# Rescheduling the last mLSTM head's finishing work within the neighbourhood-attention softmax pipeline

A Trainium2 kernel in raw Bass, reviewed for correctness before it was run.

## The reference

~~~python
import jax, jax.numpy as jnp
from jax import lax
import numpy as np
D_MODEL = 2048
BATCH = 1
SEQ = 512
DEPTH = 1
GRID_W = 64
CTX_LEN = 256
MLA_HEADS = 6
MLA_NOPE = 128
MLA_ROPE = 64
MLA_V = 128
MLA_Q_LORA = 512
MLA_KV_LORA = 256
ML_HEADS = 4
ML_DH = 192
ML_CHUNK = 64
ML_CONV = 3
NA_HEADS = 4
NA_DH = 128
NA_KR = 8
NA_KC = 16
D_FF = 256 * ((8 * D_MODEL // 3 + 255) // 256)
FFN_CONV = 3
ROPE_BASE = 10000.0
EPS = 1e-6
Q_BLOCK = 128
N_MOD = 6
MLA_W = MLA_HEADS * MLA_V
ML_W = ML_HEADS * ML_DH
NA_W = NA_HEADS * NA_DH
D_MIX = MLA_W + ML_W + NA_W
IN_SIZES = (MLA_Q_LORA, MLA_KV_LORA, MLA_ROPE, ML_W, ML_W, ML_W, ML_W, 2 * ML_HEADS, 2 * ML_HEADS, NA_W, NA_W, NA_W)
D_IN = sum(IN_SIZES)
IN_OFFSETS = tuple(sum(IN_SIZES[:i + 1]) for i in range(len(IN_SIZES) - 1))
kernel_name = 'hybrid_mla_mlstm_natten_convffn_dit'
def rmsnorm(x, g):
    xf = x.astype(jnp.float32)
    y = xf * lax.rsqrt(jnp.mean(xf * xf, axis=-1, keepdims=True) + EPS)
    return (y * g.astype(jnp.float32)).astype(x.dtype)
def dwconv(x, w, b):
    k = w.shape[0]
    pad = k // 2
    y = lax.conv_general_dilated(x, w[:, None, :].astype(x.dtype), (1,), [(pad, pad)],
                                 dimension_numbers=('NWC', 'WIO', 'NWC'), feature_group_count=x.shape[-1])
    return y + b
def axial_rope(n_tokens, dim):
    t = jnp.arange(n_tokens)
    row = (t // GRID_W).astype(jnp.float32)
    col = (t % GRID_W).astype(jnp.float32)
    n_freq = dim // 4
    inv = ROPE_BASE ** (-jnp.arange(n_freq, dtype=jnp.float32) / n_freq)
    ang = jnp.concatenate([row[:, None] * inv, col[:, None] * inv], axis=-1)
    return jnp.cos(ang), jnp.sin(ang)
def apply_rope(x, cos, sin):
    xp = x.astype(jnp.float32).reshape(x.shape[:-1] + (x.shape[-1] // 2, 2))
    x1, x2 = xp[..., 0], xp[..., 1]
    y = jnp.stack([x1 * cos - x2 * sin, x1 * sin + x2 * cos], axis=-1)
    return y.reshape(x.shape).astype(x.dtype)
def ada_mod(cond, w, b):
    return jnp.split(jax.nn.silu(cond) @ w + b, N_MOD, axis=-1)
def block_attention(q, k, v, scale):
    B, S, H, dq = q.shape
    dv = v.shape[-1]
    nb = S // Q_BLOCK
    qb = jnp.moveaxis(q.reshape(B, nb, Q_BLOCK, H, dq), 1, 0)
    def attend(qi):
        s = jnp.einsum('bqhd,bkhd->bhqk', qi, k).astype(jnp.float32) * scale
        p = jax.nn.softmax(s, axis=-1).astype(v.dtype)
        return jnp.einsum('bhqk,bkhd->bqhd', p, v)
    o = lax.map(attend, qb)
    return jnp.moveaxis(o, 0, 1).reshape(B, S, H * dv)
def mla_qkv(q_lat_in, kv_lat_in, k_rope_in, q_norm, kv_norm, w_uq, w_uk, w_uv, rope):
    B, S, _ = q_lat_in.shape
    q = (rmsnorm(q_lat_in, q_norm) @ w_uq).reshape(B, S, MLA_HEADS, MLA_NOPE + MLA_ROPE)
    c_kv = rmsnorm(kv_lat_in, kv_norm)
    k_nope = (c_kv @ w_uk).reshape(B, S, MLA_HEADS, MLA_NOPE)
    v = (c_kv @ w_uv).reshape(B, S, MLA_HEADS, MLA_V)
    q_nope, q_rope = q[..., :MLA_NOPE], q[..., MLA_NOPE:]
    k_rope = k_rope_in
    if rope is not None:
        cos, sin = rope
        q_rope = apply_rope(q_rope, cos[:, None, :], sin[:, None, :])
        k_rope = apply_rope(k_rope, cos, sin)
    k_rope = jnp.broadcast_to(k_rope[:, :, None, :], (B, S, MLA_HEADS, MLA_ROPE))
    return (jnp.concatenate([q_nope, q_rope], axis=-1), jnp.concatenate([k_nope, k_rope], axis=-1), v)
def mlstm_prepare(q_in, k_in, v_in, o_in, i_in, f_in, conv_w, conv_b, i_bias, f_bias):
    B, S, _ = q_in.shape
    qk = jax.nn.silu(dwconv(jnp.concatenate([q_in, k_in], axis=-1), conv_w, conv_b))
    def heads(a):
        return a.reshape(B, S, ML_HEADS, ML_DH).transpose(0, 2, 1, 3).astype(jnp.float32)
    def gates(a, bias):
        return (a.reshape(B, S, 2, ML_HEADS) + bias).astype(jnp.float32).transpose(2, 0, 3, 1)
    q = heads(qk[..., :ML_W])
    k = heads(qk[..., ML_W:]) * (ML_DH ** -0.5)
    v = heads(v_in)
    log_i = gates(i_in, i_bias)
    log_f = jax.nn.log_sigmoid(gates(f_in, f_bias))
    o = jax.nn.sigmoid(o_in)
    return q, k, v, log_i, log_f, o
def mlstm_scan(q, k, v, log_i, log_f, state):
    B, H, S, d = q.shape
    L = ML_CHUNK
    nc = S // L
    def chunks(a):
        return jnp.moveaxis(a.reshape((B, H, nc, L) + a.shape[3:]), 2, 0)
    lower = jnp.tril(jnp.ones((L, L), dtype=bool))
    def step(carry, inp):
        C, n, m = carry
        qc, kc, vc, li, lf = inp
        b = jnp.cumsum(lf, axis=-1)
        dmat = jnp.where(lower, b[..., :, None] - b[..., None, :] + li[..., None, :], -jnp.inf)
        g = b + m[..., None]
        m_t = jnp.maximum(g, dmat.max(axis=-1))
        w_loc = jnp.exp(dmat - m_t[..., None])
        w_st = jnp.exp(g - m_t)
        a = jnp.einsum('bhtd,bhsd->bhts', qc, kc) * w_loc
        num = w_st[..., None] * jnp.einsum('bhvd,bhtd->bhtv', C, qc) + jnp.einsum('bhts,bhsv->bhtv', a, vc)
        den = w_st * jnp.einsum('bhd,bhtd->bht', n, qc) + a.sum(axis=-1)
        h = num / jnp.maximum(jnp.abs(den), jnp.exp(-m_t))[..., None]
        b_end = b[..., -1]
        e_log = b_end[..., None] - b + li
        m_new = jnp.maximum(b_end + m, e_log.max(axis=-1))
        decay = jnp.exp(b_end + m - m_new)
        e = jnp.exp(e_log - m_new[..., None])
        C_new = decay[..., None, None] * C + jnp.einsum('bhs,bhsv,bhsd->bhvd', e, vc, kc)
        n_new = decay[..., None] * n + jnp.einsum('bhs,bhsd->bhd', e, kc)
        return (C_new, n_new, m_new), h
    state, h = lax.scan(step, state, (chunks(q), chunks(k), chunks(v), chunks(log_i), chunks(log_f)))
    return state, jnp.moveaxis(h, 0, 2).reshape(B, H, S, d)
def mlstm_bidirectional(ctx_in, lat_in):
    qc, kc, vc, lic, lfc, oc = ctx_in
    ql, kl, vl, lil, lfl, ol = lat_in
    B, H, _, d = ql.shape
    h_ctx = jnp.zeros_like(qc)
    h_lat = jnp.zeros_like(ql)
    for direction in range(2):
        if direction == 1:
            flip = lambda a: jnp.flip(a, axis=2)
        else:
            flip = lambda a: a
        init = (jnp.zeros((B, H, d, d), jnp.float32), jnp.zeros((B, H, d), jnp.float32), jnp.zeros((B, H), jnp.float32))
        st_ctx, hc = mlstm_scan(flip(qc), flip(kc), flip(vc), flip(lic[direction]), flip(lfc[direction]), init)
        _, hl = mlstm_scan(flip(ql), flip(kl), flip(vl), flip(lil[direction]), flip(lfl[direction]), st_ctx)
        h_ctx = h_ctx + flip(hc)
        h_lat = h_lat + flip(hl)
    def merge(h, o):
        return (h.transpose(0, 2, 1, 3).reshape(o.shape) * o).astype(o.dtype)
    return merge(h_ctx, oc), merge(h_lat, ol)
def neighbourhood_attention(q, k, v, k_ctx, v_ctx, rpb):
    B, S, H, d = q.shape
    rows = S // GRID_W
    kr = min(NA_KR, rows)
    kc = NA_KC
    scale = d ** -0.5
    qg = q.reshape(B, rows, GRID_W, H, d)
    kg = k.reshape(B, rows, GRID_W, H, d)
    vg = v.reshape(B, rows, GRID_W, H, d)
    cols = jnp.arange(GRID_W)
    col_idx = jnp.clip(cols - kc // 2, 0, GRID_W - kc)[:, None] + jnp.arange(kc)[None, :]
    dc = col_idx - cols[:, None] + (NA_KC - 1)
    n_loc = kr * kc
    def one_row(r):
        r0 = jnp.clip(r - kr // 2, 0, rows - kr)
        kn = lax.dynamic_slice_in_dim(kg, r0, kr, axis=1)[:, :, col_idx]
        vn = lax.dynamic_slice_in_dim(vg, r0, kr, axis=1)[:, :, col_idx]
        qr = lax.dynamic_index_in_dim(qg, r, axis=1, keepdims=False)
        dr = r0 + jnp.arange(kr) - r + (NA_KR - 1)
        bias = rpb[:, dr[None, :, None], dc[:, None, :]].astype(jnp.float32)
        s_loc = jnp.einsum('bqhd,brqchd->bhqrc', qr, kn).astype(jnp.float32) * scale + bias
        s_ctx = jnp.einsum('bqhd,bkhd->bhqk', qr, k_ctx).astype(jnp.float32) * scale
        s = jnp.concatenate([s_loc.reshape(B, H, GRID_W, n_loc), s_ctx], axis=-1)
        p = jax.nn.softmax(s, axis=-1).astype(v.dtype)
        p_loc = p[..., :n_loc].reshape(B, H, GRID_W, kr, kc)
        return (jnp.einsum('bhqrc,brqchd->bqhd', p_loc, vn)
                + jnp.einsum('bhqk,bkhd->bqhd', p[..., n_loc:], v_ctx))
    o = lax.map(one_row, jnp.arange(rows))
    return jnp.moveaxis(o, 0, 1).reshape(B, S, H * d)
def token_mixers(hn_ctx, hn_lat, w_in, mla_q_norm, mla_kv_norm, mla_w_uq, mla_w_uk, mla_w_uv,
                 ml_conv_w, ml_conv_b, ml_i_bias, ml_f_bias, na_rpb, w_out, rope, need_ctx_out):
    pc = jnp.split(hn_ctx @ w_in, IN_OFFSETS, axis=-1)
    pl = jnp.split(hn_lat @ w_in, IN_OFFSETS, axis=-1)
    mq_c, mk_c, mv_c = mla_qkv(pc[0], pc[1], pc[2], mla_q_norm, mla_kv_norm, mla_w_uq, mla_w_uk, mla_w_uv, None)
    mq_l, mk_l, mv_l = mla_qkv(pl[0], pl[1], pl[2], mla_q_norm, mla_kv_norm, mla_w_uq, mla_w_uk, mla_w_uv, rope)
    mla_scale = (MLA_NOPE + MLA_ROPE) ** -0.5
    mla_lat = block_attention(mq_l, jnp.concatenate([mk_c, mk_l], axis=1), jnp.concatenate([mv_c, mv_l], axis=1), mla_scale)
    ml_ctx, ml_lat = mlstm_bidirectional(
        mlstm_prepare(pc[3], pc[4], pc[5], pc[6], pc[7], pc[8], ml_conv_w, ml_conv_b, ml_i_bias, ml_f_bias),
        mlstm_prepare(pl[3], pl[4], pl[5], pl[6], pl[7], pl[8], ml_conv_w, ml_conv_b, ml_i_bias, ml_f_bias))
    def na_heads(a):
        return a.reshape(a.shape[0], a.shape[1], NA_HEADS, NA_DH)
    nq_c, nk_c, nv_c = na_heads(pc[9]), na_heads(pc[10]), na_heads(pc[11])
    na_lat = neighbourhood_attention(na_heads(pl[9]), na_heads(pl[10]), na_heads(pl[11]), nk_c, nv_c, na_rpb)
    out_lat = jnp.concatenate([mla_lat, ml_lat, na_lat], axis=-1) @ w_out
    if not need_ctx_out:
        return None, out_lat
    mla_ctx = block_attention(mq_c, mk_c, mv_c, mla_scale)
    na_ctx = block_attention(nq_c, nk_c, nv_c, NA_DH ** -0.5)
    out_ctx = jnp.concatenate([mla_ctx, ml_ctx, na_ctx], axis=-1) @ w_out
    return out_ctx, out_lat
def conv_ffn(hn, w_up, conv_w, conv_b, w_down):
    u = dwconv(hn @ w_up, conv_w, conv_b)
    gate, val = jnp.split(u, 2, axis=-1)
    return (jax.nn.silu(gate) * val) @ w_down
def setup_inputs(seed: int = 0) -> dict:
    key = jax.random.key(seed)
    ks = jax.random.split(key, 25)
    f32 = jnp.float32
    L = DEPTH
    def nrm(i, shape, scale):
        return jax.random.normal(ks[i], shape, f32) * scale
    return {
        'x': nrm(0, (BATCH, SEQ, D_MODEL), 1.0),
        'c': nrm(1, (BATCH, D_MODEL), 1.0),
        'ctx': nrm(2, (BATCH, CTX_LEN, D_MODEL), 1.0),
        'c_ctx': nrm(3, (D_MODEL,), 1.0),
        'ada_w': nrm(4, (L, D_MODEL, N_MOD * D_MODEL), 0.5 * D_MODEL ** -0.5),
        'ada_b': nrm(5, (L, N_MOD * D_MODEL), 0.02),
        'norm1_g': 1.0 + nrm(6, (L, D_MODEL), 0.02),
        'norm2_g': 1.0 + nrm(7, (L, D_MODEL), 0.02),
        'w_in': nrm(8, (L, D_MODEL, D_IN), D_MODEL ** -0.5),
        'mla_q_norm': 1.0 + nrm(9, (L, MLA_Q_LORA), 0.02),
        'mla_kv_norm': 1.0 + nrm(10, (L, MLA_KV_LORA), 0.02),
        'mla_w_uq': nrm(11, (L, MLA_Q_LORA, MLA_HEADS * (MLA_NOPE + MLA_ROPE)), MLA_Q_LORA ** -0.5),
        'mla_w_uk': nrm(12, (L, MLA_KV_LORA, MLA_HEADS * MLA_NOPE), MLA_KV_LORA ** -0.5),
        'mla_w_uv': nrm(13, (L, MLA_KV_LORA, MLA_HEADS * MLA_V), MLA_KV_LORA ** -0.5),
        'ml_conv_w': nrm(14, (L, ML_CONV, 2 * ML_W), ML_CONV ** -0.5),
        'ml_conv_b': nrm(15, (L, 2 * ML_W), 0.02),
        'ml_i_bias': nrm(16, (L, 2, ML_HEADS), 0.1),
        'ml_f_bias': jnp.linspace(3.0, 6.0, ML_HEADS, dtype=f32) + nrm(17, (L, 2, ML_HEADS), 0.1),
        'na_rpb': nrm(18, (L, NA_HEADS, 2 * NA_KR - 1, 2 * NA_KC - 1), 0.1),
        'w_out': nrm(19, (L, D_MIX, D_MODEL), D_MIX ** -0.5),
        'ffn_w_up': nrm(20, (L, D_MODEL, 2 * D_FF), D_MODEL ** -0.5),
        'ffn_conv_w': nrm(21, (L, FFN_CONV, 2 * D_FF), FFN_CONV ** -0.5),
        'ffn_conv_b': nrm(22, (L, 2 * D_FF), 0.02),
        'ffn_w_down': nrm(23, (L, D_FF, D_MODEL), D_FF ** -0.5),
        'final_norm_g': 1.0 + nrm(24, (D_MODEL,), 0.02),
    }
def reference(x, c, ctx, c_ctx, ada_w, ada_b, norm1_g, norm2_g, w_in, mla_q_norm, mla_kv_norm,
              mla_w_uq, mla_w_uk, mla_w_uv, ml_conv_w, ml_conv_b, ml_i_bias, ml_f_bias, na_rpb, w_out,
              ffn_w_up, ffn_conv_w, ffn_conv_b, ffn_w_down, final_norm_g):
    rope = axial_rope(x.shape[1], MLA_ROPE)
    h = x
    hc = ctx
    for l in range(DEPTH):
        last = l == DEPTH - 1
        sh1, sc1, g1, sh2, sc2, g2 = ada_mod(c[:, None, :], ada_w[l], ada_b[l])
        sh1c, sc1c, g1c, sh2c, sc2c, g2c = ada_mod(c_ctx[None, :], ada_w[l], ada_b[l])
        hn_lat = rmsnorm(h, norm1_g[l]) * (1.0 + sc1) + sh1
        hn_ctx = rmsnorm(hc, norm1_g[l]) * (1.0 + sc1c) + sh1c
        mix_ctx, mix_lat = token_mixers(hn_ctx, hn_lat, w_in[l], mla_q_norm[l], mla_kv_norm[l], mla_w_uq[l],
                                        mla_w_uk[l], mla_w_uv[l], ml_conv_w[l], ml_conv_b[l], ml_i_bias[l],
                                        ml_f_bias[l], na_rpb[l], w_out[l], rope, not last)
        h = h + g1 * mix_lat
        h = h + g2 * conv_ffn(rmsnorm(h, norm2_g[l]) * (1.0 + sc2) + sh2,
                              ffn_w_up[l], ffn_conv_w[l], ffn_conv_b[l], ffn_w_down[l])
        if not last:
            hc = hc + g1c * mix_ctx
            hc = hc + g2c * conv_ffn(rmsnorm(hc, norm2_g[l]) * (1.0 + sc2c) + sh2c,
                                     ffn_w_up[l], ffn_conv_w[l], ffn_conv_b[l], ffn_w_down[l])
    return rmsnorm(h, final_norm_g)
_drawn_inputs = setup_inputs
def setup_inputs(seed=0):
    import zlib
    import numpy as np
    out = dict(_drawn_inputs(seed))
    spreads = {}
    factors = {'ctx': 3.367,
     'ada_b': 2.983,
     'norm1_g': 8.0,
     'norm2_g': 8.0,
     'mla_q_norm': 8.0,
     'mla_kv_norm': 8.0,
     'mla_w_uq': 3.843,
     'mla_w_uk': 4.146,
     'ml_conv_w': 2.955,
     'ml_conv_b': 64.0,
     'ml_i_bias': 28.896,
     'na_rpb': 8.0,
     'ffn_conv_b': 8.0,
     'final_norm_g': 8.212}
    for name, (base, spread) in spreads.items():
        noise = np.random.default_rng([zlib.crc32(name.encode()), seed]).standard_normal(out[name].shape)
        drawn = base * np.exp(spread * noise) if base else spread * noise
        out[name] = __import__('jax').numpy.asarray(drawn.astype(out[name].dtype))
    for name, factor in factors.items():
        out[name] = (out[name] * factor).astype(out[name].dtype)
    return out
~~~

## The kernel before

This version passed the check below.

Parts that the change does not touch are left out, as marked.

~~~python
from contextlib import ExitStack
import concourse.bass as bass
from concourse import mybir
F32 = mybir.dt.float32
F32R = mybir.dt.float32r
ACT = mybir.ActivationFunctionType
ALU = mybir.AluOpType
AX_X = mybir.AxisListType.X
P = 128
DM, SEQ, CTX = 2048, 512, 256
TOK = SEQ + CTX
KT = DM // P
GRID_W = 64
ROWS = SEQ // GRID_W
MLA_H, NOPE, ROPE, MLA_V, Q_LORA, KV_LORA = 6, 128, 64, 128, 512, 256
ML_H, ML_D = 4, 192
ML_W = ML_H * ML_D
HALF = ML_D // 2
NA_H, NA_D, NA_KR, NA_KC = 4, 128, 8, 16
NA_W = NA_H * NA_D
DFF = 256 * ((8 * DM // 3 + 255) // 256)
FT = DFF // P
GROUPS = 4
GT = FT // GROUPS
MLA_SCALE = float(NOPE + ROPE) ** -0.5
NA_SCALE = float(NA_D) ** -0.5
ML_SCALE = float(ML_D) ** -0.5
EPS = 1e-6
NEG = -1e30
QT = SEQ // P
KEYT = TOK // P
RPB_W = 128
RPB_C0 = GRID_W - 1 - (NA_KC - 1)
SLAB_R = 2 * ROWS - 2
OFF = [0]
for _n in (Q_LORA, KV_LORA, ROPE, ML_W, ML_W, ML_W, ML_W, 2 * ML_H, 2 * ML_H, NA_W, NA_W, NA_W):
    OFF.append(OFF[-1] + _n)
O_QL, O_KV, O_KR, O_MQ, O_MK, O_MV, O_MO, O_I, O_F, O_NQ, O_NK, O_NV = OFF[:-1]
def _tiles(at, width):
    return [at + P * n for n in range(width // P)]
BOTH = _tiles(O_KV, KV_LORA) + [None] + _tiles(O_NK, NA_W) + _tiles(O_MK, ML_W) + _tiles(O_MV, ML_W) + _tiles(O_NV, NA_W)
LAT = _tiles(O_QL, Q_LORA) + _tiles(O_MQ, ML_W) + _tiles(O_MO, ML_W) + _tiles(O_NQ, NA_W)
IN_TILES = BOTH + LAT
NB, NI = len(BOTH), len(IN_TILES)
NFB = 4
FIRST = BOTH[:NFB] + LAT[:1]
LATER = BOTH[NFB:] + LAT[1:]
CONV = _tiles(O_MQ, ML_W) + _tiles(O_MK, ML_W)
VALS = _tiles(O_MV, ML_W) + _tiles(O_NV, NA_W)
V_COLS = P * len(VALS)
# ... lines 51 to 56 left out
KINDS = [kind_of(col) for col in LATER]
CONVS = [u for u, kind in enumerate(KINDS) if kind == "conv"]
VU = [u for u, kind in enumerate(KINDS) if kind == "value"]
def row_of(col):
    return P * IN_TILES.index(col)
R_KR = P * IN_TILES.index(None)
R_GATE = R_KR + ROPE
# ... lines 64 to 74 left out
GROUND = 210688
RING_F = 98304
T_W0 = 48768
T_X = 142976
QG_AT = 139264
SUMS_AT = 137216
def build_program(nc, A, out):
    outer = ExitStack()
    with outer:
        def sb(name, shape, dt=F32, ctx=outer):
            return ctx.enter_context(nc.sbuf_tensor(name, shape, dt))
        def ps(name, shape, ctx):
            return ctx.enter_context(nc.psum_tensor(name, shape, F32))
        def sem(name):
            return outer.enter_context(nc.semaphore(name))
        proj = nc.dram_tensor("proj", [NI * P, TOK], F32, kind="Internal").ap()
        mix = nc.dram_tensor("mix", [DM, SEQ], F32, kind="Internal").ap()
        vtok = nc.dram_tensor("vtok", [TOK, V_COLS], F32, kind="Internal").ap()
# ... lines 93 to 117 left out
        def front_sem(name):
            spent.append(front.enter_context(nc.semaphore(name)))
# ... lines 120 to 123 left out
def stage_front(nc, A, sb, ps, sem, pool_sem, proj, vtok, ones, eps, mod, bias_ada, g1col, g2col, gfcol, sc_ffn, lat):
    HB = KT // 2
    RING = 6
    NF = NFB + 1
    ORDER = (0, 2, 1, 3, 4)
    ends = []
    with ExitStack() as ctx:
# ... lines 131 to 205 left out
        REST = NI - NF
        PAIRS = REST // 2
        MID = (NB - NFB) // 2
# ... lines 209 to 644 left out
SM_AT = 58368
ML_AT = 99840
RING_AT = ML_AT + 81920
WORK_AT = 47360
ARENA = 203776
NSM_AT = 80128
LOADED = (MLA_H * MLA_V + ML_W) // P
LOW_EARLY = 6
SLOTS_R = 5
ORDER_R = (4, 5, 0, 1, 2, 3)
def stage_mix(nc, A, sb, ps, sem, proj, vtok, mix, ones, eps, front, spent, ends, lat, early):
    rrow = nc.dram_tensor("rrow", [2 * ML_H, KEYT, SEQ], F32, kind="Internal").ap()
    em = nc.dram_tensor("em", [2 * ML_H, SEQ], F32, kind="Internal").ap()
    with ExitStack() as ctx:
# ... lines 659 to 662 left out
        arena = Arena(nc, nc.sbuf_base - ARENA, ARENA)
        ml = dict(q=arena.at("l_q", [HALF, 2 * ML_H, SEQ], ML_AT),
                  k=arena.at("l_k", [HALF, 2 * ML_H, TOK], ML_AT + 16384),
                  og=arena.at("l_o", [HALF, 2 * ML_H, SEQ], ML_AT + 40960),
                  v=arena.at("l_v", [P, KEYT, 2 * ML_H, P], ML_AT + 57344),
                  causal=arena.at("l_causal", [P, 2, P], RING_AT + 4096 * SLOTS_R),
                  pick=arena.at("l_pick", [P, P], RING_AT + 4096 * SLOTS_R + 1024),
# ... lines 670 to 677 left out
def stage_mla(nc, A, arena, ps, sem, proj, ones, eps, ident, rqs, rows_st, front, spent, ends, ml, lat):
# ... lines 679 to 681 left out
    QK, KK = Q_LORA // P, KV_LORA // P
    HD = NOPE + ROPE
    PAIR = MLA_H // 2
# ... lines 685 to 699 left out
    R = arena.at("l_r_rows", [36, KEYT, SEQ], 178816)
# ... lines 701 to 731 left out
    JOBS = [("qn", h) for h in range(MLA_H)] + [("qr", i) for i in range(PAIR)] + \
           [("kn", h) for h in range(MLA_H)] + [("v", n) for n in range(KEYT)]
    with ExitStack() as c2:
# ... lines 735 to 737 left out
        with nc.Block() as block:
            @block.sync
            def _(sp):
                sp.wait_ge(gb_ok, 1)
                for d in range(2):
                    sp.dma_start(gb[32 * d:32 * d + 4, 0:1], A["i_bias"][d:d + 1, :].rearrange("o h -> h o")).then_inc(ld_gb, 16)
                    sp.dma_start(gb[32 * d:32 * d + 4, 1:2], A["f_bias"][d:d + 1, :].rearrange("o h -> h o")).then_inc(ld_gb, 16)
                pairs = proj[R_KR:R_KR + ROPE, :].rearrange("(f two) t -> two f t", two=2)
                for n in range(2):
                    for m in range(4):
# ... lines 748 to 866 left out
                                            ALU.mult).then_inc(ev[j % 2], 1)
                    dve.wait_ge(rp, 4 + 2 * i)
                    dve.wait_ge(ev[j % 2], j // 2 + 1)
                    nc.vector.tensor_tensor(q_r[:, i, :], q_r[:, i, :], t1[:, 0:SEQ], ALU.add).then_inc(rp, 1)
                    dve.wait_ge(rp, 5 + 2 * i)
                for src, dst in ((L, LS), (GI, IS)):
                    nc.vector.tensor_copy(dst[0:4, 0:CTX], src[0:4, SEQ:TOK])
                    nc.vector.tensor_copy(dst[0:4, CTX:TOK], src[0:4, 0:SEQ])
                    nc.vector.tensor_copy(dst[32:36, 0:CTX], src[32:36, SEQ:TOK][:, ::-1])
                    then(nc.vector.tensor_copy(dst[32:36, CTX:TOK], src[32:36, 0:SEQ][:, ::-1]))
                then(nc.vector.memset(E, 1.0))
                then(nc.vector.memset(E[:, 0:TOK:P], 0.0))
                nc.vector.tensor_tensor_scan(M, LS, IS, 0.0, ALU.add, ALU.max).then_inc(m_ok, 1)
                then(nc.vector.tensor_tensor_scan(B, E, LS, 0.0, ALU.mult, ALU.add))
                for t in range(1, KEYT):
                    then(nc.vector.tensor_scalar(base[:, t, 0:t], base[:, t - 1, 0:t], B[:, t * P - 1:t * P], None, ALU.add))
                then(nc.vector.tensor_tensor(IS, IS, B, ALU.subtract))
                nc.vector.tensor_copy(cnat[0:4, 0:SEQ], IS[0:4, CTX:TOK]).then_inc(c_ok, 1)
                nc.vector.tensor_copy(cnat[0:4, SEQ:TOK], IS[0:4, 0:CTX]).then_inc(c_ok, 1)
                nc.vector.tensor_copy(cnat[32:36, 0:SEQ], IS[32:36, CTX:TOK][:, ::-1]).then_inc(c_ok, 1)
                nc.vector.tensor_copy(cnat[32:36, SEQ:TOK], IS[32:36, 0:CTX][:, ::-1]).then_inc(c_ok, 1)
                dve.wait_ge(m_ok, 1)
                then(nc.vector.tensor_tensor(B, B, M, ALU.subtract))
                T0 = CTX // P
                for st in range(KEYT):
                    early = st + T0 if st < QT else st - QT
                    nc.vector.tensor_tensor(
                        R[0:4, st, :].rearrange("r (t c) -> r t c", c=P), B[0:4, CTX:TOK].rearrange("r (t c) -> r t c", c=P),
                        base[0:4, T0:KEYT, early:early + 1].to_broadcast([4, QT, P]), ALU.add).then_inc(r_ok, 1)
                    late = KEYT - 1 - st
                    nc.vector.tensor_tensor(
                        R[32:36, st, :].rearrange("r (t c) -> r t c", c=P),
                        B[32:36, CTX:TOK].rearrange("r (t c) -> r t c", c=P)[:, ::-1, ::-1],
                        base[32:36, T0:KEYT, late:late + 1][:, ::-1, :].to_broadcast([4, QT, P]), ALU.add).then_inc(r_ok, 1)
                dve.wait_ge(ct, 1)
                nc.vector.tensor_copy(ccol[:, :, :].rearrange("p k r -> p (k r)"), c_ps[:, 0:KEYT * 36]).then_inc(ce, 1)
                dve.wait_ge(ce, 1)
            @block.tensor
            def _(pe):
                for j, (kind, n) in enumerate(JOBS):
                    if j == 2:
                        pe.wait_ge(qs_ok, QK - 1)
                        for t in range(QT):
                            mm = nc.tensor.matmul(sum_ps[0][:, t:t + 1], sums[:, t * P:(t + 1) * P], ones[:, 0:1],
                                                  start=True, stop=True, skip_group_check=True)
                        mm.then_inc(ss_ok, 1)
                        pe.wait_ge(kv_ok, 1)
                        nc.tensor.matmul(sum_ps[1][:, 0:SEQ], ones[:, :], sqk[:, 0, 0:SEQ], start=True, stop=True)
                        nc.tensor.matmul(sum_ps[1][:, SEQ:TOK], ones[:, :], sqk[:, 0, SEQ:TOK], start=True, stop=True
                                         ).then_inc(ss_ok, 1)
                    if j >= 2:
                        pe.wait_ge(ev[j % 2], j // 2)
                    if j == 0:
                        pe.wait_ge(w_ld, 16)
                    if kind == "qr" and n == 0:
                        pe.wait_ge(wr_ok, 4 * QK)
                    if kind == "kn" and n == 0:
                        pe.wait_ge(wkv_ld, 32)
                        pe.wait_ge(nk_ok, KK)
                    for k in range(QK if kind[0] == "q" else KK):
                        if j == 0:
                            pe.wait_ge(qg_ok, k + 1)
                        if kind == "qn":
                            mm = nc.tensor.matmul(pj[j % 2][:, 0:SEQ], wq[:, k, n * HD:n * HD + NOPE], qg[:, k, :],
                                                  start=(k == 0), stop=(k == QK - 1))
                        elif kind == "qr":
                            for m in range(2):
                                mm = nc.tensor.matmul(pj[j % 2][:, 512 * m:512 * m + SEQ],
                                                      wr[m][:, k, 2 * n:2 * n + 2, :].rearrange("p a b -> p (a b)"),
                                                      qg[:, k, :], start=(k == 0), stop=(k == QK - 1))
                        elif kind == "kn":
                            for a, b in ((0, SEQ), (SEQ, TOK)):
                                mm = nc.tensor.matmul(pj[j % 2][:, a:b], wk[:, k, n * NOPE:(n + 1) * NOPE],
                                                      kl[:, k, a:b], start=(k == 0), stop=(k == KK - 1))
                        else:
                            half = MLA_H * MLA_V // 2
                            for m in range(2):
                                mm = nc.tensor.matmul(pj[j % 2][:, 512 * m:512 * m + half], kl[:, k, n * P:(n + 1) * P],
                                                      wv[:, k, m * half:(m + 1) * half],
                                                      start=(k == 0), stop=(k == KK - 1))
                    mm.then_inc(up, 1)
                    if (kind, n) == ("v", KEYT - 3):
                        pe.wait_ge(c_ok, 4)
                        for st in range(KEYT):
                            mm = nc.tensor.transpose(c_ps[:, st * 36:(st + 1) * 36], cnat[:, st * P:(st + 1) * P],
                                                     ident[0:36, 0:36])
                        mm.then_inc(ct, 1)
        front.close()
    return q_n, q_r, k_n, k_r, v
def stage_heads(nc, A, arena, ps, sem, proj, vtok, mix, ident, rqs, rows_st, mla, ml, na, early):
    with ExitStack() as ctx:
        banks = ps("m_banks", [P, 8, SEQ], ctx)
        def bank(a, n=1):
            return banks[:, a:a + n, :].rearrange("p a t -> p (a t)")
        q_n, q_r, k_n, k_r, v = mla
        def mla_score(mm, s, h, t):
            half = slice(ROPE * (h % 2), ROPE * (h % 2) + ROPE)
            for a, b in ((0, SEQ), (SEQ, TOK)):
                mm(s[:, a:b], q_n[:, h, t * P:(t + 1) * P], k_n[:, h, a:b], start=True, stop=False)
                last = mm(s[:, a:b], q_r[half, h // 2, t * P:(t + 1) * P], k_r[half, a:b], start=False, stop=True)
            return last
        def na_score(mm, s, h, t):
            for a, b in ((0, SEQ), (SEQ, TOK)):
                last = mm(s[:, a:b], na["q"][:, h, t * P:(t + 1) * P], na["k"][:, h, a:b], start=True, stop=True)
            return last
        def na_bias(h, t):
            return na["slab"][:, h, 2 * t:2 * t + ROWS, :].rearrange("p r c -> p (r c)")[:, ::-1]
        x_hi, x_lo, x_raw = early["x_hi"], early["x_lo"], early["x_raw"]
        w_hi, w_lo, w_raw = early["w_hi"], early["w_lo"], early["raw"]
        ml_ld = sem("l_operands_loaded")
        na_ld = sem("n2_loaded")
        nb_ld = sem("n2_bias_loaded")
        bb = sem("n2_bias_masked")
        mix_ld = [sem(f"o_mix_loaded{n}") for n in range(2)]
        one = softmax(nc, arena, SM_AT, sem, "a", MLA_H, mla_score, v, lambda t: rqs[:, t:t + 1], None, ident, 2,
                      [bank(0, 2), bank(2, 2)], bank(4, 2), bank(6))
        two = mlstm(nc, arena, sem, ml, bank)
        three = softmax(nc, arena, NSM_AT, sem, "c", NA_H, na_score, na["v"], NA_SCALE, na_bias, ident, 3,
                        [bank(0, 2), bank(3, 2)], bank(5, 2), bank(2))
        with nc.Block() as block:
            @block.sync
            def _(sp):
                sp.wait_ge(rows_st, 64)
                for dst, at, w in ((ml["q"], O_MQ, SEQ), (ml["k"], O_MK, TOK), (ml["og"], O_MO, SEQ)):
                    r = row_of(at)
                    sp.dma_start(dst[:, :, :], proj[r:r + ML_W, 0:w].rearrange("(a p) t -> p a t", p=HALF)).then_inc(ml_ld, 16)
                for kt in range(KEYT):
                    sp.dma_start(ml["v"][:, kt, :, 0:HALF], vtok[kt * P:(kt + 1) * P, 0:ML_W].rearrange("p (a c) -> p a c", c=HALF)
                                 ).then_inc(ml_ld, 16)
                sp.dma_start(ml["causal"][:, :, :], A["causal"]).then_inc(two.c_ld, 16)
                sp.dma_start(ml["pick"][:, :], A["pick"]).then_inc(two.c_ld, 16)
                for n in range(SLOTS_R):
                    two.load_rows(sp, n)
                sp.wait_ge(one.o_ok, MLA_H)
                sp.wait_ge(one.oe_ok, MLA_H)
                two.load_floors(sp)
                parts = [(na["q"][:, :, :], proj[row_of(O_NQ):row_of(O_NQ) + NA_W, 0:SEQ].rearrange("(a p) t -> p a t", p=P), na_ld)]
                parts += [(na["k"][:, 2 * n:2 * n + 2, :], proj[row_of(O_NK) + 2 * n * P:row_of(O_NK) + (2 * n + 2) * P, :].rearrange(
                    "(a p) t -> p a t", p=P), na_ld) for n in range(2)]
                parts += [(na["v"][:, 2 * n:2 * n + 2, :], vtok.rearrange("(k p) c -> p k c", p=P)[:, 2 * n:2 * n + 2, ML_W:V_COLS],
                           na_ld) for n in range(3)]
                parts.append((na["win"][:, :], A["window"], nb_ld))
                for h in range(NA_H):
                    for r in range(2):
                        src = bass.AP(A["rpb"].tensor, (h * 2 * ROWS + 1 + r) * RPB_W + 1,
                                      [[1, GRID_W], [RPB_W, SLAB_R], [1, GRID_W]])
                        parts.append((na["slab"][GRID_W * r:GRID_W * (r + 1), h, :, :], src, nb_ld))
                for n in range(SLOTS_R, two.UNITS):
                    two.load_rows(sp, n)
                    if n % KEYT == 4 and n // KEYT >= 2:
                        two.put(sp, n // KEYT - 2, mix)
                    if n >= SLOTS_R + 1:
                        for dst, src, s in parts[2 * (n - SLOTS_R - 1):2 * (n - SLOTS_R)]:
                            sp.dma_start(dst, src).then_inc(s, 16)
                two.put(sp, ML_H - 2, mix)
                two.put(sp, ML_H - 1, mix)
                sp.dma_start(w_raw[:, :, :], A["w_out"][0:1, :, :, :].rearrange("o p k m -> (o p) k m")).then_inc(early["w_ld"], 16)
                sp.wait_ge(one.stored[0], 16 * (MLA_H // 2))
                sp.wait_ge(one.stored[1], 16 * (MLA_H // 2))
                rows = mix.rearrange("(k p) t -> p k t", p=P)
                half = MLA_H * MLA_V // P
                sp.dma_start(x_raw[:, 0:half, :], rows[:, 0:half, :]).then_inc(mix_ld[0], 16)
                sp.wait_ge(two.stored, 16 * ML_H)
                sp.dma_start(x_raw[:, half:LOADED, :], rows[:, half:LOADED, :]).then_inc(mix_ld[1], 16)
            @block.tensor
            def _(pe):
                def to_mlstm(u):
                    if u == 0:
                        pe.wait_ge(ml_ld, 16 * (3 + KEYT))
                        pe.wait_ge(one.e_ok, one.UNITS)
                    two.score(pe, u)
                one.tensor(pe, to_mlstm)
                pe.wait_ge(one.oe_ok, MLA_H)
                two.tensor(pe)
                def after(u):
                    if u in (3, 4):
                        two.spread(pe, ML_H - 1, u - 3)
                def ready(u):
                    if u == 0:
                        pe.wait_ge(na_ld, 16 * 6)
                    if u == 1:
                        pe.wait_ge(two.oe_ok, 4 * ML_H)
                three.tensor(pe, None, after, ready)
            @block.vector
            def _(dve):
                one.vector(dve)
                two.vector(dve)
                dve.wait_ge(bb, NA_H)
                def after(u):
                    two.finish(dve, u)
                    if u == 11:
                        dve.wait_ge(early["hi_ok"], 1)
                        nc.vector.tensor_tensor(w_lo[:, :, :], w_raw[:, :, :], w_hi[:, :, :].bitcast(F32),
                                                ALU.subtract).then_inc(early["lo_ok"], 1)
                    if u >= 12:
                        for k in range(2 * (u - 12), min(2 * (u - 12) + 2, LOW_EARLY)):
                            dve.wait_ge(early["mh_ok"], k + 1)
                            nc.vector.tensor_tensor(x_lo[:, k, :], x_raw[:, k, :], x_hi[:, k, :].bitcast(F32),
                                                    ALU.subtract).then_inc(early["ml_ok"], 1)
                def head_low(h):
                    nc.vector.tensor_tensor(x_lo[:, LOADED + h, :], bank(2), x_hi[:, LOADED + h, :].bitcast(F32),
                                            ALU.subtract).then_inc(three.ol_ok, 1)
                three.vector(dve, after, head_low)
            @block.gpsimd
            def _(pool):
                one.gpsimd(pool)
                pool.wait_ge(one.o_ok, MLA_H)
                pool.wait_ge(one.oe_ok, MLA_H)
                def slab():
                    pool.wait_ge(nb_ld, 16 * (2 * NA_H + 1))
                    for a in range(NA_H):
                        nc.gpsimd.tensor_tensor(na["slab"][:, a, :, :], na["slab"][:, a, :, :],
                                                na["win"][:, :].unsqueeze(1).to_broadcast([P, SLAB_R, GRID_W]),
                                                ALU.add).then_inc(bb, 1)
                two.gpsimd(pool, slab)
                def after(u):
                    if u == 5:
                        two.added(pool, ML_H - 1)
                        two.gated(pool, ML_H - 1)
                three.gpsimd(pool, after)
            @block.scalar
            def _(act):
                def head_out(h):
                    if h >= 2:
                        act.wait_ge(one.stored[h % 2], 16 * (h // 2))
                    nc.scalar.activation(one.o[h % 2][:, :], bank(6), ACT.Copy).then_inc(one.oe_ok, 1)
                    act.wait_ge(one.oe_ok, h + 1)
                    act.dma_start(mix[h * P:(h + 1) * P, :], one.o[h % 2][:, :]).then_inc(one.stored[h % 2], 16)
                def drain(u):
                    two.weights(act, u)
                one.scalar(act, head_out, drain)
                two.scalar(act)
                for n in range(2):
                    act.wait_ge(one.stored[n], 16 * (MLA_H // 2))
                def head_high(h):
                    if h == 0:
                        act.wait_ge(two.hg_ok, 2 * ML_H)
                    nc.scalar.activation(x_hi[:, LOADED + h, :], bank(2), ACT.Copy).then_inc(three.oe_ok, 1)
                def after(u):
                    if u == 10:
                        act.wait_ge(early["w_ld"], 16)
                        nc.scalar.activation(w_hi[:, :, :], w_raw[:, :, :], ACT.Copy).then_inc(early["hi_ok"], 1)
                    if u >= 11:
                        for k in range(3 * (u - 11), min(3 * (u - 11) + 3, LOADED)):
                            if k == 0:
                                act.wait_ge(mix_ld[0], 16)
                            if k == MLA_H:
                                act.wait_ge(mix_ld[1], 16)
                            nc.scalar.activation(x_hi[:, k, :], x_raw[:, k, :], ACT.Copy).then_inc(early["mh_ok"], 1)
                three.scalar(act, head_high, None, after)
class Engines:
    pass
def softmax(nc, arena, at, sem, tag, heads, score, v, scale, bias, ident, lag, s_ps, t_ps, o_ps):
    D = P
    UNITS = heads * QT
    pr = [arena.at(f"{tag}_prob{n}", [P, TOK], at + 3072 * n) for n in range(lag)]
    at += 3072 * lag
    pn = [arena.at(f"{tag}_normed{n}", [P, TOK], at + 3072 * n) for n in range(lag)]
    at += 3072 * lag
    pT = [arena.at(f"{tag}_probT{n}", [P, KEYT, SEQ], at + 12288 * n) for n in range(2)]
    at += 24576
    mx, nm, rsum, rinv = (arena.at(f"{tag}_{n}", [P, UNITS], at + 96 * i) for i, n in enumerate(("max", "negmax", "sum", "inv")))
    at += 384
    sc = [arena.at(f"{tag}_score{n}", [P, TOK], at + 3072 * n) for n in range(2)] if bias else None
    f = Engines()
    f.UNITS = UNITS
    f.o = None if bias else [arena.at(f"{tag}_out{n}", [P, SEQ], at + 2048 * n) for n in range(2)]
    s_ok = sem(f"{tag}_scored")
    b_ok = sem(f"{tag}_biased")
    mx_ok = sem(f"{tag}_max_done")
    nm_ok = sem(f"{tag}_negmax_done")
    e_ok = f.e_ok = sem(f"{tag}_exp_done")
    r_ok = sem(f"{tag}_inv_done")
    n_ok = sem(f"{tag}_normed")
    t_ok = sem(f"{tag}_turned")
    ta_ok = sem(f"{tag}_turned_read_act")
    tv_ok = sem(f"{tag}_turned_read_dve")
    o_ok = f.o_ok = sem(f"{tag}_head_done")
    oe_ok = f.oe_ok = sem(f"{tag}_head_read")
    ol_ok = f.ol_ok = sem(f"{tag}_head_low") if bias else None
    f.stored = None if bias else [sem(f"{tag}_stored{n}") for n in range(2)]
    def tensor(pe, drain=None, after=None, ready=None):
        def values(h):
            pe.wait_ge(ta_ok, QT * (h + 1))
            pe.wait_ge(tv_ok, QT * (h + 1))
            if h >= 1:
                pe.wait_ge(ol_ok if bias else oe_ok, h)
            for k in range(KEYT):
                mm = nc.tensor.matmul(o_ps, v[:, k, h * D:(h + 1) * D], pT[h % 2][:, k, :],
                                      start=(k == 0), stop=(k == KEYT - 1))
            mm.then_inc(o_ok, 1)
        for u in range(UNITS + lag):
            if u < UNITS:
                if u >= 2:
                    pe.wait_ge(b_ok if bias else e_ok, u - 1)
                if ready:
                    ready(u)
                score(nc.tensor.matmul, s_ps[u % 2], u // QT, u % QT).then_inc(s_ok, 1)
                if after:
                    after(u)
            elif drain:
                drain(u - UNITS)
            if u >= lag:
                w = u - lag
                pe.wait_ge(n_ok, w + 1)
                if w >= 1:
                    pe.wait_ge(ta_ok, w)
                    pe.wait_ge(tv_ok, w)
                for k in range(KEYT):
                    mm = nc.tensor.transpose(t_ps[:, k * P:(k + 1) * P], pn[w % lag][:, k * P:(k + 1) * P], ident[:, :])
                mm.then_inc(t_ok, 1)
                if w % QT == 0 and w >= QT:
                    values(w // QT - 1)
        values(heads - 1)
    def vector(dve, after=None, head_low=None):
        def turned(w):
            h, t = w // QT, w % QT
            dve.wait_ge(t_ok, w + 1)
            if h >= 2:
                dve.wait_ge(o_ok, h - 1)
            nc.vector.tensor_copy(pT[h % 2][:, 4:KEYT, t * P:(t + 1) * P],
                                  t_ps[:, 4 * P:KEYT * P].rearrange("p (k q) -> p k q", q=P)).then_inc(tv_ok, 1)
        def inverse(u):
            dve.wait_ge(e_ok, u + 1)
            nc.vector.reciprocal(rinv[:, u:u + 1], rsum[:, u:u + 1]).then_inc(r_ok, 1)
        def low(h):
            dve.wait_ge(oe_ok, h + 1)
            head_low(h)
        for u in range(UNITS + lag):
            if u < UNITS:
                dve.wait_ge(s_ok, u + 1)
                if bias:
                    if u >= 2:
                        dve.wait_ge(e_ok, u - 1)
                    nc.vector.scalar_tensor_tensor(sc[u % 2][:, 0:SEQ], s_ps[u % 2][:, 0:SEQ], scale,
                                                   bias(u // QT, u % QT), ALU.mult, ALU.add).then_inc(mx_ok, 1)
                    nc.vector.tensor_scalar(sc[u % 2][:, SEQ:TOK], s_ps[u % 2][:, SEQ:TOK], scale, None,
                                            ALU.mult).then_inc(b_ok, 1)
                    dve.wait_ge(mx_ok, u + 1)
                    dve.wait_ge(b_ok, u + 1)
                    nc.vector.tensor_reduce(nm[:, u:u + 1], sc[u % 2][:, :], AX_X, ALU.max,
                                            negate=True).then_inc(nm_ok, 1)
                else:
                    nc.vector.tensor_reduce(mx[:, u:u + 1], s_ps[u % 2][:, 0:TOK], AX_X, ALU.max).then_inc(mx_ok, 1)
                    dve.wait_ge(mx_ok, u + 1)
                    nc.vector.tensor_scalar(nm[:, u:u + 1], mx[:, u:u + 1], scale(u % QT), -1.0, ALU.mult,
                                            ALU.mult).then_inc(nm_ok, 1)
                if after:
                    after(u)
            if lag == 3 and 1 <= u <= UNITS:
                inverse(u - 1)
            if u >= lag:
                w = u - lag
                turned(w)
                if head_low and w % QT == 1 and w > QT:
                    low(w // QT - 1)
            if lag == 2 and u < UNITS:
                inverse(u)
        if head_low:
            low(heads - 1)
    def gpsimd(pool, after=None):
        for u in range(UNITS):
            pool.wait_ge(r_ok, u + 1)
            if u >= lag:
                pool.wait_ge(t_ok, u - lag + 1)
            nc.gpsimd.tensor_scalar(pn[u % lag][:, :], pr[u % lag][:, :], rinv[:, u:u + 1], None, ALU.mult).then_inc(n_ok, 1)
            if after:
                after(u)
    def scalar(act, head_out, drain=None, after=None):
        def turned(w):
            h, t = w // QT, w % QT
            act.wait_ge(t_ok, w + 1)
            if h >= 2:
                act.wait_ge(o_ok, h - 1)
            nc.scalar.activation(pT[h % 2][:, 0:4, t * P:(t + 1) * P],
                                 t_ps[:, 0:4 * P].rearrange("p (k q) -> p k q", q=P), ACT.Copy).then_inc(ta_ok, 1)
        def out(h):
            act.wait_ge(o_ok, h + 1)
            head_out(h)
        def turn_and_out(u):
            turned(u - lag)
            if (u - lag) % QT == 1 and u - lag > QT:
                out((u - lag) // QT - 1)
        for u in range(UNITS + lag):
            if lag == 3 and u >= lag:
                turn_and_out(u)
            if u < UNITS:
                act.wait_ge(nm_ok, u + 1)
                if u >= lag:
                    act.wait_ge(n_ok, u - lag + 1)
                src, k = (sc[u % 2][:, :], 1.0) if bias else (s_ps[u % 2][:, 0:TOK], scale(u % QT))
                nc.scalar.activation(pr[u % lag][:, :], src, ACT.Exp, bias=nm[:, u:u + 1], scale=k,
# ... lines 1259 to 1268 left out
def mlstm(nc, arena, sem, ml, bank):
    ORDER = ORDER_R
    UNITS = ML_H * KEYT
    SLOTS = SLOTS_R
    AHEAD = 3
# ... lines 1274 to 1276 left out
    dinv = arena.at("g_dinv", [P, 2, SEQ], WORK_AT + 8192)
    emb = arena.at("g_em", [P, 2 * ML_H, SEQ], WORK_AT + 12288)
    ho = arena.at("g_head", [HALF, 2, SEQ], WORK_AT + 28672)
    DEN = slice(HALF, P)
# ... lines 1281 to 1304 left out
    def load_rows(sp, n):
# ... lines 1306 to 1309 left out
        for d in (1, 0):
            w = SEQ if st >= QT else lat_widths(st)[1 - d]
            t0 = st * P if st < QT and d == 0 else 0
            src = bass.AP(rrow.tensor, ((ML_H * d + h) * KEYT + st) * SEQ + t0, [[0, P], [1, w]])
            sp.dma_start(ring[s][:, at:at + w], src).then_inc(r_ld[s], 16)
            at += w
    def load_floors(sp):
        sp.dma_start(emb[DEN, :, :], bass.AP(em.tensor, 0, [[0, P - HALF], [SEQ, 2 * ML_H], [1, SEQ]])).then_inc(e_ld, 16)
    def put(sp, h, mix):
        sp.wait_ge(hg_ok, 2 * (h + 1))
# ... lines 1320 to 1331 left out
    def gpsimd(pool, extra):
# ... lines 1333 to 1340 left out
        for i in range(2, KEYT):
            mask(i)
        for h in range(1, ML_H + 1):
            for i in range(2, KEYT):
                if h < ML_H:
                    mask(h * KEYT + i)
                if h >= 2 and i == 2:
# ... lines 1348 to 1381 left out
    def floors(dve, h):
# ... lines 1383 to 1385 left out
        for d in range(2):
            dve.wait_ge(oe_ok, 4 * h + 2 * d + 1)
            if h >= 1:
                dve.wait_ge(bc_ok, 2 * (h - 1) + d + 1)
            nc.vector.scalar_tensor_tensor(dinv[DEN, d, :], num[DEN, 2 * d, :], -1.0, emb[DEN, ML_H * d + h, :],
                                           ALU.mult, ALU.max).then_inc(d_ok, 1)
        for d in range(2):
# ... lines 1393 to 1403 left out
    def vector(dve):
# ... lines 1405 to 1417 left out
        for n in range(UNITS):
            products(n)
            h, i = n // KEYT - 1, n % KEYT
            if h >= 0:
# ... lines 1422 to 1425 left out
                elif i < 5:
                    scaled(dve, h, i - 3)
    def finish(dve, u):
        h = ML_H - 1
        if u == 0:
            floors(dve, h)
# ... lines 1432 to 1437 left out
    def score(pe, n):
# ... lines 1439 to 1444 left out
        mm.then_inc(s_ok, 1)
    def spread(pe, h, d):
        pe.wait_ge(i_ok, 2 * h + d + 1)
        if 2 * h + d >= 1:
            pe.wait_ge(h_ok, 4 * h + 2 * d)
        nc.tensor.matmul(b_ps, pick[:, :], dinv[:, d, :], start=True, stop=True).then_inc(bc_ok, 1)
    def tensor(pe):
# ... lines 1452 to 1469 left out
        for n in range(UNITS):
# ... lines 1471 to 1474 left out
            if h >= 0 and i in (2, 3):
                spread(pe, h, i - 2)
    f.load_rows, f.load_floors, f.put, f.weights, f.finish = load_rows, load_floors, put, weights, finish
    f.added, f.gated = added, gated
    f.score, f.spread = score, spread
    f.tensor, f.vector, f.gpsimd, f.scalar = tensor, vector, gpsimd, scalar
    return f
def stage_tail(nc, A, out, ground, ps, sem, ones, eps, mod, sc_ffn, gfcol, early):
    PLAIN = 4
    PAIRS = FT - PLAIN
    HK = KT // 2
    D0 = KT + 2 * PLAIN
    ud = nc.dram_tensor("u_spill", [FT, P, SEQ], F32, kind="Internal").ap()
    hd = nc.dram_tensor("h_spill", [P, KT, SEQ], F32, kind="Internal").ap()
    with ExitStack() as ctx:
# ... lines 1490 to 1564 left out
        HALF_T = SEQ // 2
        EARLY, LATE = slice(0, HALF_T), slice(HALF_T, SEQ)
        SUM_AT = 4
# ... lines 1568 to 1571 left out
        SLOT = (0, 1, 2, 3, 0, 1, 2)
        FIRST_ORDER, ORDER = (0, 1, 2, 3, 4, 5, 6), (3, 0, 1, 2, 4, 5, 6)
# ... lines 1574 to 2378 left out
def layouts(x, c, ctx, c_ctx, ada_w, ada_b, norm1_g, norm2_g, w_in, mla_q_norm, mla_kv_norm,
# ... lines 2380 to 2386 left out
    def at(col):
        if col is None:
            part = np.concatenate([w_in[0][:, O_KR:O_KR + ROPE], w_in[0][:, O_I:O_I + 4 * ML_H]], axis=1)
            return np.concatenate([part, np.zeros((DM, P - part.shape[1]), part.dtype)], axis=1)
        return w_in[0][:, col:col + P]
# ... lines 2392 to 2438 left out
def kernel(**inputs):
# ... lines 2440 to 2444 left out
    A = {n: nc.dram_tensor(f"in_{n}", v.shape, mybir.dt.from_np(v.dtype), kind="ExternalInput").ap()
         for n, v in arrays.items()}
    out = nc.dram_tensor("out_T", (DM, SEQ), F32, kind="ExternalOutput").ap()
# ... lines 2448 to 2451 left out
~~~

## The change

The last mLSTM head has no later mLSTM head to hide behind, so its floors, reciprocal, broadcast, scaling, addition and gating are interleaved with the units of the neighbourhood-attention softmax. The change moves this work four units later: VectorE's `finish`, TensorE's `spread`, and the `added` and `gated` steps on GpSimd all shift by four. The first units of the new softmax then fill their pipeline without competing work, and the mLSTM tail runs once that pipeline is in steady state.

~~~diff
--- before.py
+++ after.py
@@ -1038,10 +1038,10 @@
                 one.tensor(pe, to_mlstm)
                 pe.wait_ge(one.oe_ok, MLA_H)
                 two.tensor(pe)
                 def after(u):
-                    if u in (3, 4):
-                        two.spread(pe, ML_H - 1, u - 3)
+                    if u in (7, 8):
+                        two.spread(pe, ML_H - 1, u - 7)
                 def ready(u):
                     if u == 0:
                         pe.wait_ge(na_ld, 16 * 6)
                     if u == 1:
@@ -1052,9 +1052,10 @@
                 one.vector(dve)
                 two.vector(dve)
                 dve.wait_ge(bb, NA_H)
                 def after(u):
-                    two.finish(dve, u)
+                    if u >= 4:
+                        two.finish(dve, u - 4)
                     if u == 11:
                         dve.wait_ge(early["hi_ok"], 1)
                         nc.vector.tensor_tensor(w_lo[:, :, :], w_raw[:, :, :], w_hi[:, :, :].bitcast(F32),
                                                 ALU.subtract).then_inc(early["lo_ok"], 1)
@@ -1079,9 +1080,9 @@
                                                 na["win"][:, :].unsqueeze(1).to_broadcast([P, SLAB_R, GRID_W]),
                                                 ALU.add).then_inc(bb, 1)
                 two.gpsimd(pool, slab)
                 def after(u):
-                    if u == 5:
+                    if u == 9:
                         two.added(pool, ML_H - 1)
                         two.gated(pool, ML_H - 1)
                 three.gpsimd(pool, after)
             @block.scalar
~~~

## The check

The check is the build for the chip, then a run in the instruction-level simulator with its race detector on. The run must end, and the outputs must be finite and agree with the reference within bounds. The ways it can end:

A. it passes
B. a data race: two accesses to the same memory (SBUF, PSUM or DRAM) that nothing orders, a PSUM bank conflict among them
C. a semaphore race: a wait that different increments can meet, or an increment or clear that is not ordered with a wait and can change what the wait sees
D. deadlock or hang: instructions wait on each other for ever, whether the build finds the cycle, the simulator stops, or the run times out
E. NaN or inf turns up in an output or on the way
F. wrong values: finite, but they differ from the reference by more than the check allows
G. a read of memory that was never written or still holds another tile's data, or an access out of bounds
H. the build refuses the kernel: no space, an operand or instruction that the hardware rules do not allow, or a check of the builder such as low-precision accumulation
I. the chip stops the program with an error

## The review, before the run

**Relative order inside the moved work.** All three sites move by exactly four.
- VectorE now calls `two.finish(dve, u - 4)` from u = 4. TensorE calls `two.spread` at u = 7 and 8 with index `u - 7`, still 0 and 1. GpSimd acts at u = 9 instead of 5.
- `spread` waits on `i_ok` and `h_ok`, which VectorE raises in its own shifted steps. TensorE issues `after(u)` straight after scoring unit u, so this handshake looks as sound as before.
- `u - 4` still reaches every step of `finish`, since u runs to 15.

**Buffers kept alive longer.**
- `dinv`, `emb` and `ho` start at WORK_AT + 8192, + 12288 and + 28672. `ho` ends at 47360 + 32768 = 80128, which is `NSM_AT`. The new softmax tiles therefore start just above them.
- `num` is read after `oe_ok`, so it appears to be an evacuated copy. `ready(1)` waits for `two.oe_ok` at 4 * ML_H before banks 3 and 4 are rewritten.
- Softmax three uses banks 0-1, 3-4, 5-6 and 2. Bank 7 is left, presumably for `b_ps`; its definition is not shown.
- `w_raw` is loaded only after `two.put(sp, ML_H - 1, mix)`, which waits for `hg_ok`. That still orders it after the gating.

**Waits that did not move.** ScalarE's `head_high` holds `if h == 0: act.wait_ge(two.hg_ok, 2 * ML_H)`, a wait for 8.
- `put` waits `hg_ok` at `2 * (h + 1)`, so each head contributes two. The last two belong to head 3, from `two.gated(pool, ML_H - 1)`, which now runs in GpSimd's `after(9)`. The body of `gated` is not shown, but the name and these counts leave little doubt.

When does ScalarE reach that wait? The third softmax has lag 3, so `turn_and_out(u)` runs before unit u's exponential. `out` fires when `(u - lag) % QT == 1 and u - lag > QT`. The first such u is 8, since u - lag = 5, and it calls `out(0)`, hence `head_high(0)`. At that point ScalarE has issued exponentials 0 to 7, so `e_ok` can reach only 8.

When does GpSimd reach `after(9)`?
- It must first pass `pool.wait_ge(r_ok, u + 1)` with u = 9, so `r_ok` must be 10.
- VectorE raises `r_ok` in `inverse(u)`, behind `dve.wait_ge(e_ok, u + 1)`. The tenth needs `e_ok` at 10, meaning ScalarE's exponential of unit 9.

The chain closes:
- ScalarE at u = 8 waits for `hg_ok` = 8.
- VectorE at u = 9, in `inverse(8)`, waits for `e_ok` = 9 and has 8.
- GpSimd at u = 8 waits for `r_ok` = 9 and has 8, so it never reaches u = 9.
- `hg_ok` stays at 6.

No other path supplies the missing exponentials, because one engine's stream runs in order. TensorE's `values(0)` does not help: it satisfies `o_ok` >= 1 and so lets ScalarE get as far as the `hg_ok` wait. The sync engine is also stuck, in the last `put`.

In the old version `after(5)` needed `r_ok` = 6, so `e_ok` = 6. ScalarE delivers that before u = 8, and the same wait was met. The latest GpSimd unit that works is 7, because its normalisation needs only `e_ok` = 8. A shift of two would fit there; four does not.

**Numerics and layout.** No operand, shape or arithmetic changes. Uninitialised reads and build rules are unaffected.

**Least trusted place.** The `hg_ok` wait in `head_high(0)` against GpSimd's `u == 9`. A race reported before the stall is unlikely, since the moved work keeps its own waits.

Chances: A 3%, B 2%, C 1%, D 92%, E 0.5%, F 0.5%, G 0.5%, H 0.5%, I 0%.

Forecast: D.

## The result

The version deadlocked.

~~~text
DeadlockException: Deadlock detected!
simulate(): machine quiescent with 7 timeline(s) still parked — deadlock:
  core 0 I-4369: parked on SemWait { wait: SyncWait { sync_type: semaphore, id: 237, ant_name: Some("g_head_gated"), wait_mode: sem_ge_imm, wait_value: Some(8), wait_reg: None }, receive_overhead_ns: 0 }
  core 0 I-5096: parked on SemWait { wait: SyncWait { sync_type: semaphore, id: 247, ant_name: Some("c_turned_read_act"), wait_mode: sem_ge_imm, wait_value: Some(7), wait_reg: None }, receive_overhead_ns: 12 }
  core 0 I-5694: parked on SemWait { wait: SyncWait { sync_type: semaphore, id: 250, ant_name: Some("c_head_read"), wait_mode: sem_ge_imm, wait_value: Some(1), wait_reg: None }, receive_overhead_ns: 7 }
  core 0 I-5696: parked on DeviceAcquire { device: Engine { engine: DVE, component: WAIT_STAGE }, role: OTHER, parts: DeviceParts { mask: 65535, mode: 0 } }
  core 0 I-5970: parked on SemWait { wait: SyncWait { sync_type: semaphore, id: 244, ant_name: Some("c_inv_done"), wait_mode: sem_ge_imm, wait_value: Some(9), wait_reg: None }, receive_overhead_ns: 8 }
  core 0 I-6298: parked on SemWait { wait: SyncWait { sync_type: semaphore, id: 237, ant_name: Some("g_head_gated"), wait_mode: sem_ge_imm, wait_value: Some(8), wait_reg: None }, receive_overhead_ns: 8 }
  core 0 I-6300: parked on DeviceAcquire { device: Engine { engine: Activation, component: WAIT_STAGE }, role: OTHER, parts: DeviceParts { mask: 65535, mode: 0 } }
  Core 0: DVE waits for ACT, ACT waits for PL, PL waits for DVE.
  The program has branches, so an instruction said to be still to come may never run.
  Core 0: DVE is stuck at I-5694 (TensorTensor, kernel.py:1068): c_head_read (Sem250) is 0 and must be >= 1. ACT I-6298 (Activation, kernel.py:1105) would add 1, but ACT is stuck at it; 3 more instructions would add to it.
  Core 0: ACT is stuck at I-6298 (Activation, kernel.py:1105): g_head_gated (Sem237) is 6 and must be >= 8. PL I-5981 (TensorTensor, kernel.py:1332) would add 1, but comes 7 instructions after I-5970, where PL is stuck; 1 more instruction would add to it.
  Core 0: PL is stuck at I-5970 (EventSemaphore, just before kernel.py:1233): c_inv_done (Sem244) is 8 and must be >= 9. DVE I-5703 (Reciprocal, kernel.py:1192) would add 1, but comes 6 instructions after I-5694, where DVE is stuck; 7 more instructions would add to it.
  Core 0: SP is stuck at I-4369 (DMACopy, kernel.py:1322): g_head_gated (Sem237) is 6 and must be >= 8. PL I-5981 (TensorTensor, kernel.py:1332) would add 1, but comes 7 instructions after I-5970, where PL is stuck; 1 more instruction would add to it.
[cut]
~~~

## The repair

A later version passed the same check. Against the failing version:

~~~diff
--- before.py
+++ after.py
@@ -1033,34 +1033,34 @@
                 def to_mlstm(u):
                     if u == 0:
                         pe.wait_ge(ml_ld, 16 * (3 + KEYT))
                         pe.wait_ge(one.e_ok, one.UNITS)
                     two.score(pe, u)
                 one.tensor(pe, to_mlstm)
                 pe.wait_ge(one.oe_ok, MLA_H)
                 two.tensor(pe)
                 def after(u):
-                    if u in (7, 8):
-                        two.spread(pe, ML_H - 1, u - 7)
+                    if u in (5, 6):
+                        two.spread(pe, ML_H - 1, u - 5)
                 def ready(u):
                     if u == 0:
                         pe.wait_ge(na_ld, 16 * 6)
                     if u == 1:
                         pe.wait_ge(two.oe_ok, 4 * ML_H)
                 three.tensor(pe, None, after, ready)
             @block.vector
             def _(dve):
                 one.vector(dve)
                 two.vector(dve)
                 dve.wait_ge(bb, NA_H)
                 def after(u):
-                    if u >= 4:
-                        two.finish(dve, u - 4)
+                    if u >= 2:
+                        two.finish(dve, u - 2)
                     if u == 11:
                         dve.wait_ge(early["hi_ok"], 1)
                         nc.vector.tensor_tensor(w_lo[:, :, :], w_raw[:, :, :], w_hi[:, :, :].bitcast(F32),
                                                 ALU.subtract).then_inc(early["lo_ok"], 1)
                     if u >= 12:
                         for k in range(2 * (u - 12), min(2 * (u - 12) + 2, LOW_EARLY)):
                             dve.wait_ge(early["mh_ok"], k + 1)
                             nc.vector.tensor_tensor(x_lo[:, k, :], x_raw[:, k, :], x_hi[:, k, :].bitcast(F32),
                                                     ALU.subtract).then_inc(early["ml_ok"], 1)
@@ -1075,19 +1075,19 @@
                 pool.wait_ge(one.oe_ok, MLA_H)
                 def slab():
                     pool.wait_ge(nb_ld, 16 * (2 * NA_H + 1))
                     for a in range(NA_H):
                         nc.gpsimd.tensor_tensor(na["slab"][:, a, :, :], na["slab"][:, a, :, :],
                                                 na["win"][:, :].unsqueeze(1).to_broadcast([P, SLAB_R, GRID_W]),
                                                 ALU.add).then_inc(bb, 1)
                 two.gpsimd(pool, slab)
                 def after(u):
-                    if u == 9:
+                    if u == 7:
                         two.added(pool, ML_H - 1)
                         two.gated(pool, ML_H - 1)
                 three.gpsimd(pool, after)
             @block.scalar
             def _(act):
                 def head_out(h):
                     if h >= 2:
                         act.wait_ge(one.stored[h % 2], 16 * (h // 2))
                     nc.scalar.activation(one.o[h % 2][:, :], bank(6), ACT.Copy).then_inc(one.oe_ok, 1)
~~~

## Which parts matter

Each of these was run through the same check:

- only the part of the repair at lines 1042 to 1043 (from `if u in (7, 8):`) of the failing version: deadlocked, as before
- only the part of the repair at lines 1056 to 1057 (from `if u >= 4:`) of the failing version: deadlocked, as before
- only the part of the repair at lines 1084 to 1084 (from `if u == 9:`) of the failing version: passed the check

## Why

**The fault.** GpSimd's finishing of mLSTM head 3 moved from `if u == 5:` to `if u == 9:` in its `after`. ScalarE's wait for that work did not move: `if h == 0: act.wait_ge(two.hg_ok, 2 * ML_H)`, a wait for 8. Six increments come from heads 0 to 2. The last two come from `two.gated(pool, ML_H - 1)`.

**Where each stream meets the other, in code order.**

ScalarE, trip u = 8. `turn_and_out(8)` comes before that trip's exponential. Here u - lag = 5, so `(u - lag) % QT == 1 and u - lag > QT` holds and `out(0)` calls `head_high(0)`. ScalarE waits for `hg_ok` at 8 and finds 6. It has issued exponentials 0 to 7 and has not raised `oe_ok`.

VectorE, trip u = 8. It runs `after(8)`, then `inverse(7)`, which brings `r_ok` to 8, then `turned(5)`. With w = 5 it calls `low(0)`, and `dve.wait_ge(oe_ok, h + 1)` needs 1. Only `head_high(0)` supplies that. The tool prints `c_head_read (Sem250) is 0 and must be >= 1` for I-5694. The next reciprocal, `inverse(8)`, belongs to trip 9.

GpSimd, trip u = 8. `pool.wait_ge(r_ok, u + 1)` needs 9 and finds 8: `c_inv_done (Sem244) is 8 and must be >= 9`. Its gating lies in `after(9)`, still ahead of it.

So VectorE waits for ScalarE, ScalarE for GpSimd, and GpSimd for VectorE, as the tool says: `DVE waits for ACT, ACT waits for PL, PL waits for DVE`.

**Bystanders.** TensorE is parked on `c_turned_read_act` at 7. That is w = 7, so u = 10, and ScalarE has turned only units 0 to 5. SP is parked in a `put` on `g_head_gated` at 8. Both wait on the cycle and are not part of it.

**Why it worked before.** At `u == 5` GpSimd needs `r_ok` at 6, which VectorE raises in its trip 6, before `low(0)`.

**The repair.** Line 1084, `if u == 7:`, is the cure. GpSimd reaches `after(7)` once `r_ok` is 8, and VectorE raises the eighth in trip 8 just before it would stop in `low(0)`. The gating then runs, `hg_ok` reaches 8, ScalarE raises `oe_ok`, and VectorE goes on. This removes the cycle and does not merely hide it. Run alone, it passed.

In that run `finish` still used `u - 4` and `spread` still used 7 and 8. The last `finish` step GpSimd could need there falls no later than VectorE's `after(8)`, assuming that `finish` scales in steps 3 and 4 as `vector` does. That comes before `inverse(7)`. The body of `finish` is left out, so the step numbers are an inference; the pass is not.

Lines 1042 to 1043 alone and lines 1056 to 1057 alone both deadlocked as before. They do not cure it. They bring the other two engines back in step with GpSimd, at a shift of two.

**What is not settled.** By the same counting, `u == 8` on GpSimd would also hang, since trip 8 needs `r_ok` at 9 (not run). The evidence says nothing about the speed of the working placements.

## On a chip

Yes, the program would hang on a chip too: three engine streams wait in a ring, and no later engine instruction of any of them can run ahead. The Trainium skill, "Debugging Trainium Hangs", names an unsatisfiable set of semaphore waits as a cause of hangs, and an execute that outlives its timeout ends as `NRT_TIMEOUT` or status 1204. The ring itself rests on the code and the tool's message; no chip run is shown.

## The review in hindsight

The forecast was right, and the deciding step was to put the unmoved `hg_ok` wait in `head_high(0)` at ScalarE's u = 8 and compare it with what GpSimd needs to reach `after(9)`. The limit it gave, unit 7 as the latest that works, agrees with the run of line 1084 alone, which shows that unit 7 works; unit 8 was not run.

One step is inaccurate: "VectorE at u = 9, in `inverse(8)`, waits for `e_ok` = 9 and has 8." VectorE never reaches trip 9. The step assumed that nothing would stop VectorE between `inverse(7)` and `inverse(8)`. The code has `if head_low and w % QT == 1 and w > QT: low(w // QT - 1)`, which fires at u = 8 with w = 5, and `low` begins with `dve.wait_ge(oe_ok, h + 1)`. The tool confirms this: VectorE is stuck at the `head_low` subtraction on `c_head_read`.

The conclusion holds, because `r_ok` stops at 8 either way. But the ring was drawn through the wrong VectorE semaphore, and the direct dependence of VectorE on `head_high(0)` was missed.

## What to carry to other kernels

When work is moved to a later trip of a pipelined loop, list every wait on the semaphores it raises, including those in callbacks of other engines that did not move. For each such wait, count the trip where the waiting engine stops, then check that the moved work is reachable with only the increments issued up to there. Moving all producer steps by the same distance keeps their order among themselves but says nothing about a consumer left in place. When tracing an engine, include the callbacks between its main steps: here VectorE stopped in `low(0)`, before the next reciprocal.
